# A change to a kernel

A Trainium2 kernel in raw Bass. Each change is traced through the code before it is run; then its result is given, and at the end why.

## The inputs

From the reference program:

~~~python
D_MODEL = 1024
BATCH = 1
SEQ = 1024
DEPTH = 2
DEC_BATCH = 8
DEC_SEQ = 4
PAST_LEN = 8192
PAGE_SIZE = 128
N_EVEN = (DEPTH + 1) // 2
N_ODD = DEPTH // 2
EPS = 1e-6
A_CH = 256
A_CONV = 31
B_HEAD_DIM = 64
B_HPG = 4
B_WINDOWS = (128, 512, 2048)
B_DILATIONS = (1, 4, 16)
B_GROUPS = 3
B_HEADS = B_GROUPS * B_HPG
B_SUB_WINDOW = 128
B_BLOCK = 128
N_BUCKETS = 32
MAX_DISTANCE = 2048
C_CH = 512
C_CONV = 3
D_CH = 512
D_GROUPS = 4
D_GROUP_CH = D_CH // D_GROUPS
D_CHUNK = 128
FFN_HIDDEN = -(-8 * D_MODEL // (3 * 256)) * 256
E_IN = 2 * A_CH + 3 * B_HEADS * B_HEAD_DIM
E_OUT_IN = A_CH + B_HPG * B_HEAD_DIM
O_IN = 3 * C_CH + 2 * D_CH
O_OUT_IN = C_CH + D_CH
kernel_name = "hybrid_confconv_dilattn_shortconv_gmlp_step"
~~~

The reference program's inputs, by name, type and shape:

~~~text
x_prompt: float32 [1, 1024, 1024]
x_sample: float32 [8, 4, 1024]
c_prompt: float32 [1, 1024]
c_sample: float32 [8, 1024]
state_a_conv: float32 [1, 8, 30, 256]
cache_b_kv0: float32 [1, 8, 128, 2, 4, 64]
cache_b_kv1: float32 [1, 8, 512, 2, 4, 64]
cache_b_kv2: float32 [1, 8, 2048, 2, 4, 64]
state_c_conv: float32 [1, 8, 2, 512]
rel_bias_table: float32 [32, 12]
ada_w: float32 [2, 1024, 6144]
ada_b: float32 [2, 6144]
norm_mix_g: float32 [2, 1024]
norm_ffn_g: float32 [2, 1024]
ffn_w_gate_up: float32 [2, 1024, 5632]
ffn_w_down: float32 [2, 2816, 1024]
final_norm_g: float32 [1024]
e_w_in: float32 [1, 1024, 2816]
a_conv_w: float32 [1, 31, 256]
a_conv_b: float32 [1, 256]
a_ln_g: float32 [1, 256]
a_ln_b: float32 [1, 256]
e_w_out: float32 [1, 512, 1024]
o_w_in: float32 [1, 1024, 2560]
c_conv_w: float32 [1, 3, 512]
c_conv_b: float32 [1, 512]
d_ln_g: float32 [1, 512]
d_ln_b: float32 [1, 512]
d_spatial_w: float32 [1, 4, 128, 128]
d_spatial_b: float32 [1, 4, 128]
o_w_out: float32 [1, 1024, 1024]
~~~

## The kernel

This version passes the check below. Parts that the changes do not touch are left out, as marked.

~~~python
from contextlib import ExitStack
from dataclasses import dataclass
import numpy as np
import concourse.bass as bass
from concourse import mybir
F32 = mybir.dt.float32
F32R = mybir.dt.float32r
ALU = mybir.AluOpType
ACT = mybir.ActivationFunctionType
AX_X = mybir.AxisListType.X
P = 128
D_MODEL = 1024
KT = D_MODEL // P
SEQ = 1024
NB, NS = 8, 4
S_TOK = NB * NS
TOK = SEQ + S_TOK
# ... lines 18 to 23 left out
C_CONV = 3
FFN = 2816
GROUPS = FFN // 256
N_BUCKETS, MAX_DISTANCE = 32, 2048
EPS = 1e-6
MASKED = -1e30
# ... lines 30 to 35 stand in the diff
    n = np.maximum(np.asarray(dist, dtype=np.int64), 0)
# ... lines 37 to 40 left out
def shape_constants():
    ident = np.eye(P, dtype=np.float32)
    rel = 255 - np.arange(REL)
    ok = (rel >= 0) & (rel <= P)
    prompt = np.zeros((N_BUCKETS + 1, 3, REL), np.float32)
# ... lines 46 to 48 left out
    onehot = np.zeros((N_BUCKETS, 6, 160), np.float32)
    mask = np.zeros((P, 3, 160), np.float32)
    steps = np.zeros((P, NS), np.float32)
# ... lines 52 to 57 left out
        onehot[t5_bucket(dist), s, np.arange(160)] = 1.0
    for g in (1, 2):
        dist = np.concatenate([(P - j) * DILATIONS[g], np.zeros(S_TOK, np.int64)])
        onehot[t5_bucket(dist), 3 + g, np.arange(160)] = 1.0
    mask[:, 0, :P] = np.where(j[None, :] >= row_s[:, None], 0.0, MASKED)
# ... lines 63 to 73 stand in the diff
    weights: str = ""
    col: int = 0
    role: str = ""
    layer: int = 0
    gate: int = 0
    src: str = ""
    slot: int = 0
# ... lines 81 to 86 stand in the diff
    nt: int = 0
    taps: tuple = ()
    k: int = 0
    k_tiles: list = None
    vec: int = 0
    c: int = 0
    ext: int = 0
    rel: int = 0
    rels: int = 0
    x: int = 0
    v: int = 0
    new: int = 0
    qk: object = None
    tr: dict = None
    pv: object = None
    kt: int = 0
    rows: int = 0
    tp: int = 0
    tn: int = 0
    tok: int = 0
    out: int = 0
# ... lines 108 to 144 stand in the diff
        for j, role in enumerate("qkv"):
            dense("project", "e_w_in", 2 + 3 * j + g, role=role, g=g)
# ... lines 147 to 168 stand in the diff
                      tp=take("misc"), tn=take("misc"), pv=take("big")))
    items.append(Item("combine", big=take("big", 2)))
    dense("down", "e_w_out", 1, layer=0, gate=2, src="mid", slot=1, ready=2)
# ... lines 172 to 178 stand in the diff
    norm(1, 0)
    items.append(Item("c_load"))
# ... lines 181 to 196 left out
    for j in range(2):
        dense("down", "o_w_out", 2 + j, layer=1, gate=2, src="h", slot=j, ready=5 + j)
# ... lines 199 to 216 stand in the diff
    base = (nc.sbuf_base + 31) // 32 * 32
    top = [base]
    TILE4 = TOK * 4
    def region(nbytes):
        top[0] += nbytes
        return top[0] - nbytes
# ... lines 223 to 229 stand in the diff
    def keep(name, shape, dt=F32):
        size = (int(np.prod(shape[1:])) * 4 + 31) // 32 * 32
        small[0] += size
        return at(name, small[0] - size, shape, dt)
# ... lines 234 to 238 left out
    w_raw = [at(f"w_raw{s}", R_W + 8192 * s, [P, 2048]) for s in range(NRAW)]
    w_hi = [at(f"w_hi{s}", R_W + 8192 * (2 + s), [P, 2048], F32R) for s in range(2)]
    w_lo = [at(f"w_lo{s}", R_W + 8192 * (4 + s), [P, 2048], F32R) for s in range(2)]
# ... lines 242 to 250 stand in the diff
    q_new = at("q_new", small[0] - 2048, [P, 3, 2, S_TOK])
    k_new = at("k_new", small[0] - 2048 + 768, [P, 3, 2, S_TOK])
# ... lines 253 to 259 left out
    x_tok = at("x_tok", R_MH, [P, 8, D_MODEL])
    xs_tok = at("xs_tok", R_T, [S_TOK, D_MODEL])
# ... lines 262 to 268 left out
    oh_s = at("oh_s", R_HH + 12800, [N_BUCKETS, 6, 160])
    mask_s = at("mask_s", R_HH + 16640, [P, 3, 160])
# ... lines 271 to 276 stand in the diff
    conv_a = at("conv_a", R_MH + 2 * TILE4, [P, 2, TOK])
    sig = at("sig", R_ML + 2 * TILE4, [P, 2, TOK])
# ... lines 279 to 296 left out
    den_s = at("den_s", R_T + 14848, [P, 4])
# ... lines 298 to 304 stand in the diff
    wsT = at("wsT", R_ML + 2 * TILE4 + 2048, [P, 4, P])
# ... lines 306 to 317 left out
    with ExitStack() as ctx:
        ps = ctx.enter_context(nc.psum_tensor("ps", [P, 8, 512], F32))
        def big(t):
            return ps[:, 3 * (t % 2):3 * (t % 2) + 3, :]
        def misc(q):
            return ps[:, 6 + q % 2, :]
        def sem(name):
            return ctx.enter_context(nc.semaphore(name))
        in_loaded, x_loaded, tabs_loaded = sem("in_loaded"), sem("x_loaded"), sem("tabs_loaded")
        raw_loaded = [sem(f"raw_loaded{s}") for s in range(NRAW)]
        w_hi_done, w_lo_done = sem("w_hi_done"), sem("w_lo_done")
        x_done = sem("x_done")
        big_ready, misc_ready = sem("big_ready"), sem("misc_ready")
        big_free = [sem(f"big_free{s}") for s in range(2)]
        misc_free = [sem(f"misc_free{s}") for s in range(2)]
        act_link, dve_link, pool_link = sem("act_link"), sem("dve_link"), sem("pool_link")
        c_silu, consts_made, tab_made, rel_made = sem("c_silu"), sem("consts_made"), sem("tab_made"), sem("rel_made")
        rel_stored, x_stored, x_back = sem("rel_stored"), sem("x_stored"), sem("x_back")
# ... lines 336 to 344 left out
        bias_loaded, bias_fixed, k_stored, kv_stored = (
            sem("bias_loaded"), sem("bias_fixed"), sem("k_stored"), sem("kv_stored"))
# ... lines 347 to 356 left out
        def big_evacuated(e, t):
            e.wait_ge(big_free[t % 2], t // 2 + 1)
        def misc_evacuated(e, q):
            e.wait_ge(misc_free[q % 2], q // 2 + 1)
        def in_blocks(dst, tile, do):
            do(dst[:, 0:2 * BLK].rearrange("p (b n) -> p b n", b=2), tile[:, 0:2, 0:BLK])
# ... lines 363 to 381 stand in the diff
        def steps(i, first, per_turn):
            return first if i is None else i * per_turn + first
# ... lines 384 to 396 left out
        def _(sp):
            def as_project(w):
                return w.rearrange("p (k n) -> p k n", k=KT)
            def as_down(w):
# ... lines 401 to 412 stand in the diff
                row = 0
                for name in names:
# ... lines 415 to 420 left out
                    sp.dma_start(vrow[row:row + k, set_, :], flat.rearrange("(r n) -> r n", n=P)).then_inc(in_loaded, 16)
# ... lines 422 to 450 stand in the diff
                                    .then_inc(raw_loaded[r % NRAW], 16)
                            else:
# ... lines 453 to 459 stand in the diff
                        kv, b = divmod(c, NB)
                        if 3 <= c < NB + 3:
                            sp.wait_ge(misc_ready, smp.kt + 5 * (c - 3) + 5)
                        elif c >= NB + 3:
                            sp.wait_ge(v_used, c - 3 - NB + 1)
# ... lines 465 to 490 left out
        def _(act):
            link = [0]
            def own(ins):
                link[0] += 1
# ... lines 495 to 525 stand in the diff
                        act.activation(tmp[:, 2, :] if k == 0 else nt[:, k, :], x[:, k, :], ACT.Square).then_inc(sq_made, 1)
# ... lines 527 to 538 left out
                    if it.kind == "final":
                        for m in range(1, 9, 2):
                            t = it.out + m
                            act.wait_ge(big_ready, t + 1)
# ... lines 543 to 549 stand in the diff
                        if it.role == "a_gate":
# ... lines 551 to 571 left out
                        elif it.role == "c_out":
# ... lines 573 to 579 stand in the diff
                        act.wait_ge(misc_ready, it.misc + m + 1)
                        act.activation(st_out[0:n, m:m + w // 256, :].rearrange("p a n -> p (a n)"),
                                       misc(it.misc + m)[0:n, 0:w], ACT.Copy).then_inc(misc_free[(it.misc + m) % 2], 1)
# ... lines 583 to 612 left out
                elif it.kind == "attend":
                    g = it.g
                    def store(j):
# ... lines 616 to 624 left out
                        else:
# ... lines 626 to 632 stand in the diff
                            act.wait_ge(misc_ready, it.tr[j] + 1)
                            act.activation(pt[:, j % 2, 0:w], misc(it.tr[j])[:, 0:w], ACT.Copy)\
                                .then_inc(misc_free[it.tr[j] % 2], 1)
# ... lines 636 to 645 left out
                elif it.kind == "ln":
                    nt_, C, first = it.nt, it.nt * P, 0 if it.which == "a" else 2
# ... lines 648 to 686 left out
                elif it.kind == "ffn":
                    first = 2 * GROUPS * it.layer
# ... lines 689 to 701 left out
                    with act.Fori(0, PAIRS) as i:
                        for k in range(2):
                            v0 = u + 2 + 3 * k
# ... lines 705 to 711 stand in the diff
                        act.wait_ge(cst_stored, 32)
# ... lines 713 to 733 left out
        def _(dve):
            link = [0]
            def own(ins):
                link[0] += 1
                ins.then_inc(dve_link, 1)
                dve.wait_ge(dve_link, link[0])
# ... lines 740 to 749 left out
            def low(dst, hi, src):
                return dve.tensor_tensor(dst, src, hi.bitcast(F32), ALU.subtract)
            for it in plan:
                if it.kind == "setup":
# ... lines 754 to 757 left out
# ... lines 758 to 774 stand in the diff
                        dve.tensor_copy(rel_rep[:, n, 0:REL], misc(q)[:, 0:REL]).then_inc(misc_free[q % 2], 1)
                    for n in range(2):
# ... lines 777 to 782 left out
                        if n == 1:
# ... lines 784 to 790 stand in the diff
                    dve.tensor_tensor(mod[:, 6 * layer + cb // 4, 2 * (cb % 4):2 * (cb % 4) + 2, :],
                                      misc(it.misc)[:, 0:18].rearrange("p (m c) -> p m c", m=2),
                                      vecs[:, col:col + 2].unsqueeze(2).to_broadcast([P, 2, 9]), ALU.add)\
                        .then_inc(misc_free[it.misc % 2], 1)
                elif it.kind in ("norm", "final"):
# ... lines 796 to 801 left out
# ... lines 802 to 810 stand in the diff
                    big_evacuated(dve, it.big)
# ... lines 812 to 819 stand in the diff
# ... lines 820 to 885 left out
                elif it.kind in ("conv", "c_conv"):
# ... lines 887 to 901 left out
                    for k in taps:
                        for m in range(2):
                            w = vecs[:, w0 + width * k + col + m:w0 + width * k + col + m + 1]
                            for sample in range(2):
# ... lines 906 to 911 left out
                                else:
                                    dve.wait_ge(done, before - 4 + 2 * m + sample + 1)
                                    ins = dve.scalar_tensor_tensor(dst, src, w, dst, ALU.mult, ALU.add)
                                ins.then_inc(done, 1)
                        before += 4
                elif it.kind == "tokens":
# ... lines 918 to 921 left out
                    for sb in range(8):
                        q = it.v + sb
                        dve.wait_ge(misc_ready, q + 1)
                        dve.tensor_copy(v_tok[:, sb, :], misc(q)[:, 0:256]).then_inc(misc_free[q % 2], 1)
                    dve.wait_ge(misc_ready, it.new + 1)
                    dve.tensor_copy(kv_rows.rearrange("p k c -> p (k c)"), misc(it.new)[0:S_TOK, :])\
# ... lines 928 to 939 stand in the diff
                            s = sc[:, i % 2, 0:2 * nk].rearrange("p (h k) -> p h k", h=2)
                            dve.wait_ge(misc_ready, q + 1)
                            ins = dve.tensor_tensor(s, misc(q)[:, 0:2 * nk].rearrange("p (h k) -> p h k", h=2),
                                                    bias[:, 2 * a:2 * a + 2, 256 - nk:256], ALU.add)
                            ins.then_inc(misc_free[q % 2], 1)
                            misc_evacuated(dve, q)
# ... lines 946 to 952 stand in the diff
                elif it.kind == "ln":
                    C, first = it.nt * P, 0 if it.which == "a" else 2
# ... lines 955 to 962 left out
                    for m in range(1, it.nt):
                        ins = dve.tensor_tensor(s, v[:, 0, :] if m == 1 else s, v[:, m, :], ALU.add)
# ... lines 965 to 968 left out
                    for m in range(it.nt):
                        ins = dve.scalar_tensor_tensor(blocks(v[:, m, :]), big(it.big)[:, :, 0:BLK], -float(D_MODEL // C),
# ... lines 971 to 1034 left out
                elif it.kind == "combine":
                    rows = nat.rearrange("p g n a c -> p g (n a) c")
                    C = comb
# ... lines 1038 to 1040 left out
                    for g in range(3):
                        ins = dve.tensor_tensor(C[:, 1 + g], C[:, 0], rows[:, g, :, 130:132], ALU.subtract)
# ... lines 1043 to 1140 left out
        def _(pool):
            link = [0]
            def own(ins):
                link[0] += 1
                ins.then_inc(pool_link, 1)
                pool.wait_ge(pool_link, link[0])
# ... lines 1147 to 1153 stand in the diff
                pool.wait_ge(w_lo_done, splits[0])
# ... lines 1155 to 1162 left out
            for it in plan:
                if it.kind == "setup":
                    pool.dma_start(tab, A["rel_bias_table"]).then_inc(tabs_loaded, 16)
                    pool.dma_start(oh_p, A["rel_prompt"]).then_inc(tabs_loaded, 16)
                    pool.dma_start(oh_s, A["rel_sample"]).then_inc(tabs_loaded, 16)
                    pool.dma_start(mask_s, A["mask_sample"]).then_inc(tabs_loaded, 16)
# ... lines 1169 to 1176 stand in the diff
# ... lines 1177 to 1181 left out
# ... lines 1182 to 1188 stand in the diff
                    pool.wait_ge(scales_made, n + 1)
                    for k in range(KT + 1):
# ... lines 1191 to 1196 left out
                        if k:
                            pool.wait_ge(nhi_made, 8 * n + k)
# ... lines 1199 to 1205 stand in the diff
                        moved[0] += 1
                elif it.kind == "tokens":
# ... lines 1208 to 1213 left out
                    pool.dma_start(bias, src).then_inc(bias_loaded, 16)
                    if g == 2:
                        pool.wait_ge(bias_loaded, 48)
                        splits_done()
                        pool.memset(bias[64:128, :, 128:192], MASKED).then_inc(bias_fixed, 1)
                elif it.kind == "x_back":
# ... lines 1220 to 1225 stand in the diff
                elif it.kind == "sample":
                    pool.wait_ge(big_ready, by_role["v", 2].big + 2)
# ... lines 1228 to 1238 left out
                elif it.kind == "ffn":
                    u = it.unit
                    split_lo(u + 1)
                    split_lo(u + 2)
# ... lines 1243 to 1249 stand in the diff
                elif it.kind == "d_load":
                    pool.wait_ge(big_ready, by_role["d_v", 0].big + 1)
                    pool.dma_start(ws_raw, A["d_spatial_w"][0].rearrange("g i j -> i g j")).then_inc(d_loaded, 16)
# ... lines 1253 to 1262 left out
        def _(pe):
            def big_slot(t, i=None):
                if t >= 2:
                    pe.wait_ge(big_free[t % 2], steps(i, t // 2, 12))
            def misc_slot(q):
                if q >= 2:
                    pe.wait_ge(misc_free[q % 2], q // 2)
# ... lines 1270 to 1280 left out
            def project(u, t, i=None, first=None):
                pe.wait_ge(w_lo_done, steps(i, u + 1, 6))
                halves = [w[u % 2].rearrange("p (k n) -> p k n", k=KT) for w in (w_hi, w_lo)]
# ... lines 1284 to 1286 left out
            def down(u, t, x_hi, x_lo, i=None):
                pe.wait_ge(w_lo_done, steps(i, u + 1, 6))
                halves = [w[u % 2].rearrange("p (k n) -> p k n", k=2) for w in (w_hi, w_lo)]
                for m in range(KT):
                    dense_tile(t + m, 2, lambda s, k: halves[s][:, k, m * P:m * P + P], x_hi, x_lo, i)
            def mean(t, src):
                big_slot(t)
                for b in range(3):
                    mm = pe.matmul(big(t)[:, b, 0:BLK], mean_w, src[:, b * BLK:b * BLK + BLK], start=True, stop=True)
# ... lines 1296 to 1302 stand in the diff
                        mm = pe.transpose(misc(it.vec)[:, col:col + n], vrow[0:n, set_, :], ident[0:n, 0:n])
# ... lines 1304 to 1311 left out
                    for m in range(2):
                        for half in range(2):
                            at_ = 240 * m + 120 * half
# ... lines 1315 to 1328 stand in the diff
                        misc_slot(q)
                        pe.matmul(misc(q)[:, 0:REL], tab_b[:, n, :], oh_p[:, n // HPG, :], start=True, stop=True)\
                            .then_inc(misc_ready, 1)
                    for n in range(2):
                        q = it.rels + n
                        misc_slot(q)
                        for s in range(3):
                            mm = pe.matmul(misc(q)[:, 160 * s:160 * s + 160],
                                           tab_s[:, max(0, 3 * n + s - 3)].rearrange("k h t -> k (h t)"),
# ... lines 1338 to 1351 stand in the diff
                    mean(it.big, tmp[:, 2, :])
                    if it.kind == "final":
                        pe.wait_ge(y_scaled, KT)
# ... lines 1355 to 1384 left out
                elif it.kind == "tokens":
# ... lines 1386 to 1399 left out
                    for n, sb in enumerate(it.k_tiles):
                        misc_slot(it.k + n)
                        for m in range(2):
                            mm = pe.transpose(misc(it.k + n)[:, m * P:m * P + P], qkv[:, 2 + m, sb * P:sb * P + P], ident)
# ... lines 1404 to 1410 stand in the diff
                            for h in range(2):
# ... lines 1412 to 1418 left out
                        if 0 <= i - 1 < 16:
                            j, n, q = i - 1, key_tiles(g, (i - 1) // 2), it.tr[i - 1]
                            pe.wait_ge(exp_done, 16 * g + j + 1)
                            misc_slot(q)
# ... lines 1423 to 1429 stand in the diff
                            misc_slot(q)
# ... lines 1431 to 1586 left out
    arrays, A, O = {}, {}, {}
# ... lines 1588 to 1590 left out
        A[name] = nc.dram_tensor(f"in_{name}", a.shape, mybir.dt.from_np(a.dtype), kind="ExternalInput").ap()
# ... lines 1592 to 1596 left out
~~~

## The check

Each version is built for the chip and then run in the instruction-level simulator with its race detector on. The run must end, and the outputs must be finite and agree with the reference within bounds. A version can fail by a data race, a semaphore race, a deadlock, NaN or inf, wrong values, a read of memory that it has not written, or a refusal by the build. The simulator fills memory that was never written with NaN and refuses most reads of bytes that still belong to an earlier tile. The race detector takes semaphore waits and drains, with what follows from them, as order. Queue order serves between TensorE's matmuls and transposes, except in the row-tile case below; on another engine it does not order a compute instruction's write after an earlier compute instruction's read, whatever the distance. It also counts as data races, when nothing orders them, two engines on one PSUM bank and 32-partition quadrant, reads included; two matmuls from different row tiles of one tiling mode into one bank and quadrant; and two Pool instructions in which different Q7 cores both read or both write the same 16 partitions, the cores being counted from each operand's start partition. A wait on an engine's compute instruction covers its earlier compute instructions. Most reads of SBUF or PSUM bytes last written under another tensor's name are refused, padding included.

## Change 1, to the kernel above

~~~diff
--- before.py
+++ after.py
@@ -30,6 +30,7 @@
 REL = 383
 EXT_A = A_CONV - 1
 EXT_C = C_CONV - 1
+ADA_UNITS = 2 * 6 * D_MODEL // 256
 V_ADA, V_MIX, V_FFN, V_FIN, V_AW, V_AB, V_ALG, V_ALB, V_CW, V_CB, V_DLG, V_DLB, V_ALL = (
     0, 96, 112, 128, 136, 198, 200, 202, 204, 216, 220, 224, 228)
 def t5_bucket(dist):
@@ -63,11 +64,11 @@
     mask[:, 0, P:] = np.where((col_b[None] == row_b[:, None]) & (col_s[None] <= row_s[:, None]), 0.0, MASKED)
     own = (col_b[None] == row_b[:, None]) & (col_s[None] == row_s[:, None])
     mask[:, 1:, P:] = np.where(own, 0.0, MASKED)[:, None]
-    return {"ident": ident, "rel_prompt": prompt, "rel_sample": onehot, "mask_sample": mask, "row_step": steps}
+    return {"ident": ident, "rel_prompt": prompt, "rel_sample": onehot, "mask_sample": mask, "row_step": steps,
+            "pair_sum": np.tile(np.eye(9, dtype=np.float32), (2, 1))}
 @dataclass(eq=False)
 class Item:
     kind: str
-    raw: int = None
     unit: int = None
     big: int = None
     misc: int = None
@@ -81,6 +82,7 @@
     ready: int = 0
     first: int = None
     g: int = None
+    i: int = 0
     j: int = None
     n: int = 0
     which: object = 0
@@ -108,37 +110,37 @@
 def key_tiles(g, sb):
     return 2 if (g == 0 and sb > 0) or (g == 1 and sb % 2 == 1) else 1
 def make_plan():
-    n = {"raw": 0, "unit": 0, "big": 0, "misc": 0, "norm": 0}
+    n = {"unit": 0, "big": 0, "misc": 0, "norm": 0}
     def take(what, count=1):
         n[what] += count
         return n[what] - count
     items = []
-    ada_next = [0]
-    waiting = []
-    def load_waiting():
-        while waiting:
-            waiting.pop(0).raw = take("raw")
-    def ada(count):
-        for _ in range(count):
-            if ada_next[0] < 48:
-                items.append(Item("ada", k=ada_next[0], raw=None, misc=take("misc")))
-                waiting.append(items[-1])
-                ada_next[0] += 1
+    ada_units, ada_open = [], []
+    def ada_out():
+        while ada_open:
+            items.append(Item("ada_out", k=ada_open.pop().k, misc=take("misc")))
+    def ada():
+        ada_out()
+        if len(ada_units) < ADA_UNITS:
+            ada_units.append(Item("ada", k=len(ada_units), unit=take("unit"), misc=take("misc")))
+            ada_open.append(ada_units[-1])
+            items.append(ada_units[-1])
     def dense(kind, weights, col, **kw):
-        items.append(Item(kind, weights=weights, col=col, raw=take("raw"), unit=take("unit"),
+        items.append(Item(kind, weights=weights, col=col, unit=take("unit"),
                           big=take("big", 2 if kind == "project" else 8), **kw))
-        load_waiting()
-    items.append(Item("setup", vec=take("misc"), c=take("misc"), ext=take("misc"), rel=take("misc", 12),
-                      rels=take("misc", 2), x=take("big", KT)))
-    ada(8)
-    load_waiting()
+    items.append(Item("setup", vec=take("misc"), c=take("misc"), ext=take("misc")))
+    for k in range(KT):
+        ada()
+        items.append(Item("x_in", k=k, x=take("big")))
+    ada_out()
+    items.append(Item("rel", rel=take("misc", 12), rels=take("misc", 2)))
     def norm(layer, which):
         items.append(Item("norm", layer=layer, which=which, n=take("norm"), big=take("big")))
     norm(0, 0)
     dense("project", "e_w_in", 1, role="a_gate", first=0)
-    ada(4)
+    ada()
     dense("project", "e_w_in", 0, role="a_lin")
-    ada(4)
+    ada()
     items.append(Item("a_state", misc=take("misc", 2)))
     tap = 0
     for g in range(3):
@@ -147,22 +149,26 @@
             if tap < A_CONV:
                 items.append(Item("conv", taps=(tap, min(A_CONV, tap + 4))))
                 tap += 4
-            ada(4)
+            ada()
         k_tiles = {0: [7], 1: [1, 3, 5, 7], 2: list(range(8))}[g]
         items.append(Item("tokens", g=g, v=take("misc", 8), new=take("misc"), k_tiles=k_tiles,
                           k=take("misc", len(k_tiles))))
         if g == 2:
             items.append(Item("ln", which="a", nt=2, big=take("big", 2)))
         qk, tr, pv = {}, {}, {}
-        for i in range(16 + 2):
+        for i in range(16 + 3):
+            if i % 2 == 0:
+                ada()
             if i < 16:
                 qk[i] = take("misc")
             if 0 <= i - 1 < 16:
                 tr[i - 1] = take("misc")
             if 0 <= i - 2 < 16:
                 pv[i - 2] = take("misc")
-        items.append(Item("attend", g=g, qk=qk, tr=tr, pv=pv))
-    ada(48)
+            items.append(Item("attend", g=g, i=i, qk=qk, tr=tr, pv=pv))
+    while len(ada_units) < ADA_UNITS:
+        ada()
+    ada_out()
     items.append(Item("x_back"))
     dense("down", "e_w_out", 0, layer=0, gate=2, src="mid", slot=0, ready=1)
     items.append(Item("sample", new=take("misc"), qk=take("big"), kt=take("misc", 8 * 5), rows=take("misc"),
@@ -172,7 +178,7 @@
     items.append(Item("gate_sample", layer=0, gate=2))
     def ffn(layer):
         norm(layer, 1)
-        items.append(Item("ffn", layer=layer, first=n["norm"] - 1, raw=take("raw", 3 * GROUPS),
+        items.append(Item("ffn", layer=layer, first=n["norm"] - 1,
                           unit=take("unit", 3 * GROUPS), big=take("big", 12 * GROUPS)))
         items.append(Item("gate_sample", layer=layer, gate=5))
     ffn(0)
@@ -199,18 +205,9 @@
     items.append(Item("gate_sample", layer=1, gate=2))
     ffn(1)
     items.append(Item("final", n=take("norm"), big=take("big"), out=take("big", 9)))
-    user = {}
-    for it in items:
-        if it.kind == "ada":
-            user[it.raw] = ("misc", it.misc)
-        elif it.kind in ("project", "down"):
-            user[it.raw] = ("unit", it.unit)
-        elif it.kind == "ffn":
-            for i in range(3 * GROUPS):
-                user[it.raw + i] = ("unit", it.unit + i)
-    return items, user, n
+    return items
 def build_trunk(nc: bass.Bass, A: dict, O: dict):
-    plan, raw_user, totals = make_plan()
+    plan = make_plan()
     NRAW = 2
     def align(n):
         return (n + 31) // 32 * 32
@@ -223,7 +220,7 @@
     R_X, R_HH, R_HL = region(KT * TILE4), region(KT * TILE4), region(KT * TILE4)
     R_MH, R_ML = region(4 * TILE4), region(4 * TILE4)
     R_W = region(6 * 8192)
-    R_T = region(17152)
+    R_T = region(KT * TILE4 // 2)
     def at(name, off, shape, dt=F32):
         return nc.alloc_sbuf_tensor_at(name, shape, dt, offset=off)[:]
     small = [top[0]]
@@ -242,9 +239,11 @@
     tmp = at("tmp", R_T, [P, 4, TOK])
     ident = keep("ident_sb", [P, P])
     mean_w = keep("mean_w", [P, P])
-    eps = keep("eps", [P, 1])
+    eps = keep("eps", [P, 16])
+    pair_sum = at("pair_sum_sb", small[0] - 64 + 4, [18, 9])
     vecs = keep("vecs", [P, V_ALL])
-    csT = keep("csT", [P, KT, 9])
+    cs = keep("cs", [P, KT, 2, 9], F32R)
+    small_cs = small[0] - 576
     mod = keep("mod", [P, 12, KT, 9])
     acc_s = keep("acc_s", [P, KT, S_TOK])
     new_qk = keep("new_qk", [P, 512])
@@ -271,6 +270,7 @@
     row_step = at("row_step", R_HH + 18560, [P, NS])
     bias_s0 = at("bias_s0", R_HH + 18592, [P, 3, 160])
     tab_s = at("tab_s", R_HH + 20512, [N_BUCKETS, 3, HPG, S_TOK])
+    ada_rows = [at("ada_rows0", R_HH + 25600, [18, 256]), at("ada_rows1", R_X + 32768, [18, 256])]
     rel_rep = at("rel_rep", R_HL, [P, 12, 384])
     qkv = at("qkv", R_X, [P, 6, SEQ])
     v_tok = at("v_tok", R_X + 24576, [P, 8, 256])
@@ -298,7 +298,7 @@
     nat = at("nat", R_HL, [P, 3, 8, 2, 132])
     comb = at("comb", R_HL + 25344, [P, 8, 16, 2])
     cext_p = at("cext_p", R_T + 2 * TILE4, [P, 2, EXT_C + SEQ])
-    cext_s = at("cext_s", R_T + 2 * TILE4 + align(2 * (EXT_C + SEQ) * 4), [P, 2, NB, EXT_C + NS])
+    cext_s = at("cext_s", small_cs, [P, 2, NB, EXT_C + NS])
     u_fm = at("u_fm", R_MH, [P, 4, TOK])
     ln_t = at("ln_t", R_ML, [P, 2, TOK])
     ws_raw = at("ws_raw", R_ML + 2 * TILE4, [P, 4, P])
@@ -363,19 +363,22 @@
             return do(dst[:, 2 * BLK:TOK], tile[:, 2, 0:BLK])
         def blocks(ap):
             return ap.rearrange("p (b n) -> p b n", b=3)
-        unit_raw, unit_big = {}, {}
+        unit_end = {}
         for it in plan:
-            if it.kind in ("project", "down"):
-                unit_raw[it.unit], unit_big[it.unit] = it.raw, it.big
+            if it.kind == "ada":
+                unit_end[it.unit] = (misc_ready, it.misc + 1)
+            elif it.kind in ("project", "down"):
+                unit_end[it.unit] = (big_ready, it.big + (2 if it.kind == "project" else 8))
             elif it.kind == "ffn":
-                for n in range(3 * GROUPS):
-                    unit_raw[it.unit + n] = it.raw + n
-                unit_big[it.unit], unit_big[it.unit + 1] = it.big, it.big + 2
+                unit_end[it.unit], unit_end[it.unit + 1] = (big_ready, it.big + 2), (big_ready, it.big + 4)
                 for g in range(1, GROUPS + 1):
-                    for n, t in enumerate((0, 2, 4) if g < GROUPS else (0,)):
-                        unit_big[it.unit + 3 * g - 1 + n] = it.big + 4 + 12 * (g - 1) + t
+                    for n, t in enumerate((2, 4, 12) if g < GROUPS else (8,)):
+                        unit_end[it.unit + 3 * g - 1 + n] = (big_ready, it.big + 4 + 12 * (g - 1) + t)
         attends = [it for it in plan if it.kind == "attend"]
         dense_items = [it for it in plan if it.kind in ("project", "down")]
+        ada_outs = [it for it in plan if it.kind == "ada_out"]
+        x_tiles = [it.x for it in plan if it.kind == "x_in"]
+        ada_misc = {it.k: it.misc for it in plan if it.kind == "ada"}
         by_role = {(it.role, it.j or it.g or 0): it for it in dense_items if it.kind == "project"}
         K_STORES = (2, 4, 8)
         PAIRS = (GROUPS - 1) // 2
@@ -401,12 +404,12 @@
                 return w.rearrange("p (k n) -> p k n", k=2)
             def load_raw(r, view, src):
                 if r >= NRAW:
-                    kind, number = raw_user[r - NRAW]
-                    sp.wait_ge(w_lo_done if kind == "unit" else misc_ready, number + 1)
+                    sp.wait_ge(w_lo_done, r - NRAW + 1)
                 sp.dma_start(view(w_raw[r % NRAW]), src).then_inc(raw_loaded[r % NRAW], 16)
             def columns(w, c):
                 return w.rearrange("(k p) n -> p k n", p=P)[:, :, 256 * c:256 * c + 256]
             sp.dma_start(ident, A["ident"]).then_inc(in_loaded, 16)
+            sp.dma_start(pair_sum, A["pair_sum"]).then_inc(in_loaded, 16)
             for set_, names in enumerate((
                     ("ada_b",), ("norm_mix_g", "norm_ffn_g", "final_norm_g"),
                     ("a_conv_w", "a_conv_b", "a_ln_g", "a_ln_b", "c_conv_w", "c_conv_b", "d_ln_g", "d_ln_b"))):
@@ -422,29 +425,30 @@
                     row += k
             sp.dma_start(c_rows[0:1, :], A["c_prompt"]).then_inc(in_loaded, 16)
             sp.dma_start(c_rows[1:9, :], A["c_sample"]).then_inc(in_loaded, 16)
-            for n in range(8):
-                sp.dma_start(x_tok[:, n, :], A["x_prompt"][0, n * P:(n + 1) * P, :]).then_inc(x_loaded, 16)
-            sp.dma_start(xs_tok, A["x_sample"].rearrange("b s d -> (b s) d")).then_inc(x_loaded, 16)
-            loads = sorted((it for it in plan if it.raw is not None), key=lambda it: it.raw)
+            loads = sorted((it for it in plan if it.unit is not None), key=lambda it: it.unit)
             smp = next(it for it in plan if it.kind == "sample")
             last_before_sample = next(it for it in dense_items if it.weights == "e_w_out" and it.col == 1)
             for it in loads:
+                if it.unit == 1:
+                    for n in range(8):
+                        sp.dma_start(x_tok[:, n, :], A["x_prompt"][0, n * P:(n + 1) * P, :]).then_inc(x_loaded, 16)
+                    sp.dma_start(xs_tok, A["x_sample"].rearrange("b s d -> (b s) d")).then_inc(x_loaded, 16)
                 if it.kind == "ada":
                     layer, cb = divmod(it.k, 24)
-                    load_raw(it.raw, as_project, columns(A["ada_w"][layer], cb))
+                    load_raw(it.unit, as_project, columns(A["ada_w"][layer], cb))
                 elif it.kind == "project":
-                    load_raw(it.raw, as_project, columns(A[it.weights][0], it.col))
+                    load_raw(it.unit, as_project, columns(A[it.weights][0], it.col))
                 elif it.kind == "down":
-                    load_raw(it.raw, as_down, A[it.weights][0][256 * it.col:256 * it.col + 256, :]
+                    load_raw(it.unit, as_down, A[it.weights][0][256 * it.col:256 * it.col + 256, :]
                              .rearrange("(k p) n -> p k n", p=P))
                 elif it.kind == "ffn":
                     up = A["ffn_w_gate_up"][it.layer].rearrange("(k p) n -> p k n", p=P)
                     down = A["ffn_w_down"][it.layer].rearrange("(k p) n -> p k n", p=P)
-                    load_raw(it.raw, as_project, up[:, :, 0:256])
-                    load_raw(it.raw + 1, as_project, up[:, :, FFN:FFN + 256])
+                    load_raw(it.unit, as_project, up[:, :, 0:256])
+                    load_raw(it.unit + 1, as_project, up[:, :, FFN:FFN + 256])
                     with sp.Fori(0, PAIRS) as i:
                         for n in range(6):
-                            r, k = it.raw + 2 + n, n // 3
+                            r, k = it.unit + 2 + n, n // 3
                             sp.wait_ge(w_lo_done, i * 6 + (it.unit + 3 + n - NRAW))
                             if n % 3 == 2:
                                 sp.dma_start(as_down(w_raw[r % NRAW]), down[:, bass.ds(i * 4 + 2 * k, 2), :])\
@@ -453,7 +457,7 @@
                                 col = i * 512 + (256 * (1 + k) + (FFN if n % 3 else 0))
                                 sp.dma_start(as_project(w_raw[r % NRAW]), up[:, :, bass.ds(col, 256)])\
                                     .then_inc(raw_loaded[r % NRAW], 16)
-                    load_raw(it.raw + 3 * GROUPS - 1, as_down, down[:, 2 * GROUPS - 2:2 * GROUPS, :])
+                    load_raw(it.unit + 3 * GROUPS - 1, as_down, down[:, 2 * GROUPS - 2:2 * GROUPS, :])
                 if it is last_before_sample:
                     sp.wait_ge(big_ready, by_role["v", 2].big + 2)
                     for c in range(2 * NB):
@@ -495,31 +499,35 @@
                 ins.then_inc(act_link, 1)
                 act.wait_ge(act_link, link[0])
             def split_hi(u, i=None, raw_turn=0):
-                r = unit_raw[u]
-                act.wait_ge(raw_loaded[r % NRAW], steps(i, 16 * (r // NRAW + 1), 16 * 6 // NRAW))
+                act.wait_ge(raw_loaded[u % NRAW], steps(i, 16 * (u // NRAW + 1), 16 * 6 // NRAW))
                 if u >= 2:
-                    act.wait_ge(big_ready, steps(i, unit_big[u - 1], 24))
-                act.activation(w_hi[u % 2], w_raw[r % NRAW], ACT.Copy).then_inc(w_hi_done, 1)
+                    act.wait_ge(unit_end[u - 2][0], steps(i, unit_end[u - 2][1], 24))
+                act.activation(w_hi[u % 2], w_raw[u % NRAW], ACT.Copy).then_inc(w_hi_done, 1)
             def evacuate(t, func, dst, i=None, **kw):
                 act.wait_ge(big_ready, steps(i, t + 1, 24))
                 return act.activation(blocks(dst), big(t)[:, :, 0:BLK], func, **kw).then_inc(big_free[t % 2], 1)
             for it in plan:
                 if it.kind == "setup":
-                    act.wait_ge(in_loaded, 16 * 15)
+                    act.wait_ge(in_loaded, 16 * 16)
                     act.activation(c_rows, c_rows, ACT.Silu).then_inc(c_silu, 1)
-                    for k in range(KT):
-                        if k % 2 == 0:
-                            continue
-                        act.wait_ge(big_ready, it.x + k + 1)
-                        act.activation(x[:, k, 0:SEQ].rearrange("p (b n) -> p b n", b=2), big(it.x + k)[:, 0:2, :], ACT.Copy)
-                        act.activation(x[:, k, SEQ:TOK], big(it.x + k)[:, 2, 0:S_TOK], ACT.Copy)\
-                            .then_inc(big_free[(it.x + k) % 2], 1)
+                    split_hi(0)
+                elif it.kind == "ada":
+                    split_hi(it.unit + 1)
+                    if it.k == 8:
+                        act.wait_ge(x_stored, 16)
+                    act.wait_ge(misc_ready, it.misc + 1)
+                    act.activation(ada_rows[it.k >= 8], misc(it.misc)[0:18, 0:256], ACT.Copy)\
+                        .then_inc(misc_free[it.misc % 2], 1)
+                elif it.kind == "x_in" and it.k % 2:
+                    act.wait_ge(big_ready, it.x + 1)
+                    act.activation(x[:, it.k, 0:SEQ].rearrange("p (b n) -> p b n", b=2), big(it.x)[:, 0:2, :], ACT.Copy)
+                    act.activation(x[:, it.k, SEQ:TOK], big(it.x)[:, 2, 0:S_TOK], ACT.Copy)\
+                        .then_inc(big_free[it.x % 2], 1)
                 elif it.kind in ("norm", "final"):
                     n = it.n
                     if n == 0:
-                        split_hi(0)
-                        for k in range(KT):
-                            big_evacuated(act, plan[0].x + k)
+                        for t in x_tiles:
+                            big_evacuated(act, t)
                     else:
                         act.wait_ge(x_done, n)
                     for k in range(KT):
@@ -543,7 +551,7 @@
                             act.activation(y_rows[:, m, :].rearrange("p (b n) -> p b n", b=2), big(t)[:, 0:2, :], ACT.Copy)\
                                 .then_inc(big_free[t % 2], 1)
                 elif it.kind == "project":
-                    if it.unit + 1 in unit_raw:
+                    if it.unit + 1 in unit_end:
                         split_hi(it.unit + 1)
                     for m in range(2):
                         t = it.big + m
@@ -573,7 +581,7 @@
                             big_evacuated(act, t)
                             act.activation(mid_hi[:, it.j, m, :], tmp[:, m, :], ACT.Copy).then_inc(mixed_hi, 1)
                 elif it.kind == "down":
-                    if it.unit + 1 in unit_raw:
+                    if it.unit + 1 in unit_end:
                         split_hi(it.unit + 1)
                 elif it.kind == "a_state":
                     for m, (n, w) in enumerate(((EXT_A, 256), (120, 512))):
@@ -626,7 +634,7 @@
                             for r in range(2):
                                 act.dma_start(rows.rearrange("(i r) c -> r i c", r=16)[2 * sb + r], src[64 * r:64 * r + 64, :])\
                                     .then_inc(o_stored[step % 4], 16)
-                    for i in range(16 + 3):
+                    for i in (it.i,):
                         if 0 <= i - 1 < 16:
                             j = i - 1
                             w = 256 * key_tiles(g, j // 2)
@@ -705,7 +713,7 @@
                             split_hi(v0 + 1, i)
                             hidden(1 + k, it.big + 4 + 12 * k, i, lambda: split_hi(v0 + 2, i))
                             split_hi(v0 + 3, i)
-                    if u + 3 * GROUPS in unit_raw:
+                    if u + 3 * GROUPS in unit_end:
                         split_hi(u + 3 * GROUPS)
                 elif it.kind == "c_conv":
                     if it.j:
@@ -758,17 +766,20 @@
                     dve.wait_ge(misc_ready, it.vec + 1)
                     dve.tensor_copy(vecs, misc(it.vec)[:, 0:V_ALL]).then_inc(misc_free[it.vec % 2], 1)
                     dve.wait_ge(misc_ready, it.c + 1)
-                    dve.tensor_copy(csT.rearrange("p k c -> p (k c)"), misc(it.c)[:, 0:9 * KT]).then_inc(misc_free[it.c % 2], 1)
+                    c_tile = misc(it.c)[:, 0:9 * KT].rearrange("p (k c) -> p k c", k=KT)
+                    own(dve.tensor_copy(cs[:, :, 0, :], c_tile))
+                    low(cs[:, :, 1, :], cs[:, :, 0, :], c_tile).then_inc(misc_free[it.c % 2], 1)
                     dve.wait_ge(tabs_loaded, 16 * 6)
                     dve.wait_ge(misc_ready, it.ext + 1)
                     own(dve.tensor_copy(st_fm, misc(it.ext)[:, 0:2 * NB * EXT_A]))
                     dve.tensor_copy(tab_s, tab.rearrange("k (g h) -> k g h", g=3).unsqueeze(3)
                                     .to_broadcast([N_BUCKETS, 3, HPG, S_TOK])).then_inc(misc_free[it.ext % 2], 1)
                     dve.tensor_copy(tab_b[0:N_BUCKETS], tab.unsqueeze(2).to_broadcast([N_BUCKETS, 12, P])).then_inc(tab_made, 1)
-                    for k in range(0, KT, 2):
-                        dve.wait_ge(big_ready, it.x + k + 1)
-                        dve.tensor_copy(x[:, k, 0:SEQ].rearrange("p (b n) -> p b n", b=2), big(it.x + k)[:, 0:2, :])
-                        dve.tensor_copy(x[:, k, SEQ:TOK], big(it.x + k)[:, 2, 0:S_TOK]).then_inc(big_free[(it.x + k) % 2], 1)
+                elif it.kind == "x_in" and it.k % 2 == 0:
+                    dve.wait_ge(big_ready, it.x + 1)
+                    dve.tensor_copy(x[:, it.k, 0:SEQ].rearrange("p (b n) -> p b n", b=2), big(it.x)[:, 0:2, :])
+                    dve.tensor_copy(x[:, it.k, SEQ:TOK], big(it.x)[:, 2, 0:S_TOK]).then_inc(big_free[it.x % 2], 1)
+                elif it.kind == "rel":
                     for n in range(12):
                         q = it.rel + n
                         dve.wait_ge(misc_ready, q + 1)
@@ -784,7 +795,7 @@
                             own(dve.tensor_tensor(bias_s0[:, 1:3, :], misc(q)[:, 160:480].rearrange("p (g n) -> p g n", g=2),
                                                   mask_s[:, 1:3, :], ALU.add))
                         dve.engine_nop().then_inc(misc_free[q % 2], 1)
-                elif it.kind == "ada":
+                elif it.kind == "ada_out":
                     layer, cb = divmod(it.k, 24)
                     dve.wait_ge(misc_ready, it.misc + 1)
                     col = V_ADA + 48 * layer + 2 * cb
@@ -802,9 +813,7 @@
                     if not final:
                         c = 6 * it.layer + 3 * it.which + 1
                         g0 = (V_FFN if it.which else V_MIX) + 8 * it.layer
-                        ada_last = [a for a in plan if a.kind == "ada" and a.k // 4 == c][-1]
-                        misc_evacuated(dve, ada_last.misc)
-                        misc_evacuated(dve, ada_last.misc - 1)
+                        misc_evacuated(dve, ada_outs[4 * c + 3].misc)
                         dve.scalar_tensor_tensor(mod[:, c, :, :], mod[:, c, :, :], 1.0,
                                                  vecs[:, g0:g0 + KT].unsqueeze(2).to_broadcast([P, KT, 9]), ALU.add, ALU.mult)\
                             .then_inc(scales_made, 1)
@@ -812,8 +821,8 @@
                     dve.reciprocal(total, root).then_inc(rs_made, 1)
                     dve.wait_ge(rs_made, n + 1)
                     if n == 0:
-                        for k in range(KT):
-                            big_evacuated(dve, plan[0].x + k)
+                        for t in x_tiles:
+                            big_evacuated(dve, t)
                         dve.wait_ge(rel_stored, 32)
                     def scaled(k):
                         dve.tensor_tensor(nt[:, k, :], x[:, k, :], total, ALU.mult).then_inc(xn_made, 1)
@@ -928,12 +937,13 @@
                         .then_inc(misc_free[it.new % 2], 1)
                 elif it.kind == "attend":
                     g = it.g
-                    dve.wait_ge(k_stored, 16 * K_STORES[g])
-                    if g == 2:
-                        dve.wait_ge(bias_fixed, 1)
-                    else:
-                        dve.wait_ge(bias_loaded, 16 * (g + 1))
-                    for i in range(16 + 2):
+                    if it.i == 0:
+                        dve.wait_ge(k_stored, 16 * K_STORES[g])
+                        if g == 2:
+                            dve.wait_ge(bias_fixed, 1)
+                        else:
+                            dve.wait_ge(bias_loaded, 16 * (g + 1))
+                    for i in (it.i,):
                         if i < 16:
                             step, a, n = 16 * g + i, i % 2, key_tiles(g, i // 2)
                             nk, q = P * n, it.qk[i]
@@ -946,7 +956,7 @@
                             if step >= 4:
                                 dve.wait_ge(o_stored[step % 4], o_stores(step - 4))
                             dve.tensor_reduce(o_rows[:, step % 4, 130:132], s, AX_X, ALU.max, negate=True).then_inc(sc_max, 1)
-                        if i >= 2:
+                        if 2 <= i < 18:
                             step, q = 16 * g + i - 2, it.pv[i - 2]
                             dve.wait_ge(misc_ready, q + 1)
                             dve.tensor_copy(o_rows[:, step % 4, 0:128], misc(q)[:, 0:128]).then_inc(misc_free[q % 2], 1)
@@ -1147,7 +1157,7 @@
             splits = [0]
             def split_lo(u, i=None):
                 pool.wait_ge(w_hi_done, steps(i, u + 1, 6))
-                pool.tensor_tensor(w_lo[u % 2], w_raw[unit_raw[u] % NRAW], w_hi[u % 2].bitcast(F32), ALU.subtract)\
+                pool.tensor_tensor(w_lo[u % 2], w_raw[u % NRAW], w_hi[u % 2].bitcast(F32), ALU.subtract)\
                     .then_inc(w_lo_done, 1)
                 splits[0] = u + 1
             def splits_done():
@@ -1169,8 +1179,12 @@
                     pool.dma_start(row_step, A["row_step"]).then_inc(tabs_loaded, 16)
                     pool.dma_start(st_rows, A["state_a_conv"][0].rearrange("(h b) t c -> (b t) h c", h=2))\
                         .then_inc(tabs_loaded, 16)
-                    for k in range(KT):
-                        big_evacuated(pool, it.x + k)
+                    split_lo(0)
+                elif it.kind == "ada":
+                    split_lo(it.unit + 1)
+                elif it.kind == "rel":
+                    for t in x_tiles:
+                        big_evacuated(pool, t)
                     pool.dma_start(d_x, x.rearrange("p k n -> p (k n)")).then_inc(x_stored, 16)
                     misc_evacuated(pool, it.rel + 11)
                     misc_evacuated(pool, it.rel + 10)
@@ -1182,7 +1196,6 @@
                 elif it.kind == "norm":
                     n, c = it.n, 6 * it.layer + 3 * it.which
                     if n == 0:
-                        split_lo(0)
                         pool.wait_ge(rel_stored, 32)
                     if n == 3:
                         pool.wait_ge(vd_stored, 16)
@@ -1199,7 +1212,7 @@
                             pool.tensor_tensor(h_lo[:, k - 1, :], nt[:, k - 1, :], h_hi[:, k - 1, :].bitcast(F32),
                                                ALU.subtract).then_inc(h_ready, 1)
                 elif it.kind in ("project", "down"):
-                    if it.unit + 1 in unit_raw:
+                    if it.unit + 1 in unit_end:
                         split_lo(it.unit + 1)
                     if it.kind == "project" and it.weights == "o_w_in" and moved[0] < NB:
                         move_caches(moved[0])
@@ -1220,6 +1233,7 @@
                     last = attends[-1]
                     misc_evacuated(pool, last.pv[15])
                     misc_evacuated(pool, last.pv[14])
+                    misc_evacuated(pool, ada_outs[-1].misc)
                     pool.wait_ge(x_stored, 16)
                     pool.wait_ge(k_stored, 16 * K_STORES[2])
                     pool.dma_start(x.rearrange("p k n -> p (k n)"), d_x).then_inc(x_back, 16)
@@ -1243,7 +1257,7 @@
                     with pool.Fori(0, PAIRS) as i:
                         for n in range(6):
                             split_lo(u + 3 + n, i)
-                    if u + 3 * GROUPS in unit_raw:
+                    if u + 3 * GROUPS in unit_end:
                         split_lo(u + 3 * GROUPS)
                 elif it.kind == "c_load":
                     pool.dma_start(cst_rows, A["state_c_conv"][0].rearrange("b t c -> (b t) c")).then_inc(c_loaded, 16)
@@ -1296,7 +1310,7 @@
                 mm.then_inc(big_ready, 1)
             for it in plan:
                 if it.kind == "setup":
-                    pe.wait_ge(in_loaded, 16 * 15)
+                    pe.wait_ge(in_loaded, 16 * 16)
                     pe.wait_ge(consts_made, 1)
                     col = 0
                     for set_, n in enumerate((V_MIX, V_AW - V_MIX, V_ALL - V_AW)):
@@ -1315,14 +1329,15 @@
                             mm = pe.transpose(misc(it.ext)[:, at_:at_ + 120], st_rows[0:120, half, m * P:m * P + P],
                                               ident[0:120, 0:120])
                     mm.then_inc(misc_ready, 1)
+                elif it.kind == "x_in":
+                    k, t = it.k, it.x
                     pe.wait_ge(x_loaded, 16 * 9)
-                    for k in range(KT):
-                        t = it.x + k
-                        big_slot(t)
-                        for n in range(8):
-                            pe.transpose(big(t)[:, n // 4, (n % 4) * P:(n % 4) * P + P], x_tok[:, n, k * P:k * P + P], ident)
-                        pe.transpose(big(t)[:, 2, 0:S_TOK], xs_tok[:, k * P:k * P + P], ident[0:S_TOK, 0:S_TOK])\
-                            .then_inc(big_ready, 1)
+                    big_slot(t)
+                    for n in range(8):
+                        pe.transpose(big(t)[:, n // 4, (n % 4) * P:(n % 4) * P + P], x_tok[:, n, k * P:k * P + P], ident)
+                    pe.transpose(big(t)[:, 2, 0:S_TOK], xs_tok[:, k * P:k * P + P], ident[0:S_TOK, 0:S_TOK])\
+                        .then_inc(big_ready, 1)
+                elif it.kind == "rel":
                     pe.wait_ge(tab_made, 1)
                     for n in range(12):
                         q = it.rel + n
@@ -1338,14 +1353,22 @@
                                            oh_s[:, 3 * n + s, :], start=True, stop=True)
                         mm.then_inc(misc_ready, 1)
                 elif it.kind == "ada":
-                    r = it.raw
-                    pe.wait_ge(raw_loaded[r % NRAW], 16 * (r // NRAW + 1))
+                    pe.wait_ge(w_lo_done, it.unit + 1)
                     misc_slot(it.misc)
-                    w = w_raw[r % NRAW].rearrange("p (k n) -> p k n", k=KT)
+                    halves = [w[it.unit % 2].rearrange("p (k n) -> p k n", k=KT) for w in (w_hi, w_lo)]
+                    for k in range(KT):
+                        pe.matmul(misc(it.misc)[0:18, 0:256], cs[:, k].rearrange("p a c -> p (a c)"), halves[0][:, k, :],
+                                  start=(k == 0), stop=False, skip_group_check=True)
+                    for k in range(KT):
+                        mm = pe.matmul(misc(it.misc)[0:9, 0:256], cs[:, k, 0, :], halves[1][:, k, :],
+                                       start=False, stop=(k == KT - 1), skip_group_check=True)
+                    mm.then_inc(misc_ready, 1)
+                elif it.kind == "ada_out":
+                    misc_evacuated(pe, ada_misc[it.k])
+                    misc_slot(it.misc)
                     for m in range(2):
-                        for k in range(KT):
-                            mm = pe.matmul(misc(it.misc)[:, 9 * m:9 * m + 9], w[:, k, m * P:m * P + P], csT[:, k, :],
-                                           start=(k == 0), stop=(k == KT - 1))
+                        mm = pe.matmul(misc(it.misc)[:, 9 * m:9 * m + 9], ada_rows[it.k >= 8][:, m * P:m * P + P], pair_sum,
+                                       start=True, stop=True)
                     mm.then_inc(misc_ready, 1)
                 elif it.kind in ("norm", "final"):
                     pe.wait_ge(sq_summed, 7 * (it.n + 1))
@@ -1404,7 +1427,7 @@
                         mm.then_inc(misc_ready, 1)
                 elif it.kind == "attend":
                     g = it.g
-                    for i in range(16 + 2):
+                    for i in (it.i,):
                         if i < 16:
                             sb, a, n, q = i // 2, i % 2, key_tiles(g, i // 2), it.qk[i]
                             misc_slot(q)
@@ -1423,7 +1446,7 @@
                             for c in range(2 * n):
                                 mm = pe.transpose(misc(q)[:, c * P:c * P + P], sc[:, j % 2, c * P:c * P + P], ident)
                             mm.then_inc(misc_ready, 1)
-                        if i >= 2:
+                        if 2 <= i < 18:
                             j, n, q = i - 2, key_tiles(g, (i - 2) // 2), it.pv[i - 2]
                             sb, a = j // 2, j % 2
                             misc_evacuated(pe, it.tr[j])
~~~

### Trace

1. The diff in order.
- Constants: ADA_UNITS = 2·6·1024/256 = 48, and a new input `pair_sum` [18,9].
- Plan: `raw` is dropped, each ada takes a unit and a misc tile, `ada_out` takes a second misc tile, and setup is divided into `x_in` and `rel`. Attend is one item per i.
- Memory: R_T 17152 to 16896, eps [P,16] with `pair_sum` 4 bytes inside, `cs` F32R replacing csT, `ada_rows` in R_HH and R_X, `cext_s` over cs.
- `unit_end` replaces `unit_raw` and `unit_big`.
- SP: one more in_loaded DMA, and x loads before unit 1.
- ACT, DVE, Pool, PE: ada splitting, row evacuation, the pair-sum matmul, divided setup, and per-i attention. Pool's x_back gains one wait.

2. Plan counts. Setup takes misc 0, 1, 2. In the first loop ada k takes 3+2k and ada_out k takes 4+2k, so ada 7 is 17 and its output is 18. rel is 19..30 and rels 31, 32. Later calls: 2 after the a projections, 9 in the q/k/v loops, and 10 even i (0..18) in each of three groups. That makes 8+2+9+30 = 49 calls for 48 units; the last only emits ada_out 47. None is left open.

3. Weight slots. Load r waits `w_lo_done >= r-1`, so unit r-2 has been split. Pool's split waited on w_hi_done, which covers ACT's read too. split_hi(2) waits misc_ready ≥ 4, the end of ada 0; split_hi(8) waits the end of ada 6, misc_ready ≥ 16. Pool writes w_lo[u%2] after w_hi_done u+1 and inherits that order. Each `raw_loaded` slot has one DMA in flight at a time.

4. FFN. Units u and u+1 end at big+2 and big+4. For g=1, units u+2, u+3, u+4 end at big+6, big+8, big+16. At i=1, splitting u+9 needs u+7 finished: big+28. The code waits unit_end[u+1]+24 = big+28. A middle trip, i=3, gives big+76, again the down of the preceding group. After the loop, unit u+31 ends at big+4+108+12 = big+124, before the final down at big+132. SP's loop waits unit+1+n for load unit+2+n, which is r-1. These counts hold.

5. Is cs complete before PE reads it? DVE writes cs hi under `own`, then cs lo, which increments misc_free[1]. Ada 0 is misc 3, and `misc_slot` waits misc_free[1] ≥ 1. That is the cs-lo increment, and the earlier DVE copy is covered. The subtraction has one PSUM input.

6. Ada arithmetic. The first 8 matmuls write 18 rows by 256 columns: cs_hi·w_hi and cs_lo·w_hi. The next 8 add cs_hi·w_lo into rows 0..8. By the Trainium skill's PSUM page, a matmul without first_mm adds where the bits are set, and they are set for those columns. All groups are sequential within one bank. Only lo·lo is dropped. Then ada_rows.T @ pair_sum adds rows c and c+9, giving [128,9] for each m. Output m=1 starts a group that clears bits, but the m=0 data stays and nothing more accumulates on it. The 18 columns are 1152 bytes into DVE's old [m,c] read as before.

   Correction to the last figure: 18 fp32 columns are 72 bytes; DVE reads `misc[:,0:18]`, exactly those.

7. ada_rows reuse. PE waits for ada's evacuation before ada_out reads. ACT's next write waits misc_ready ≥ next ada+1; PE issues that ada after ada_out, so its completion covers the earlier read. Rows 0 occupies R_HH+25600..26624; tab_s ends at 22048. Rows 1 occupies R_X+32768..33792, exactly after v_tok and at the region end.

8. Does rows 1 destroy x too early? k=8 comes after norm 0 and a_gate. ACT waits `x_stored` 16. Its misc_ready wait follows a_gate's matmuls, which need the normalised h, so DVE's reads of x[7] are finished. x_back now waits ada_out 47's evacuation, which follows PE's last read of rows 1, then reloads all of x.

9. Misc ring under attention. For even i the order is ada_out, ada, qk[i], tr[i-1], pv[i-2] in plan and PE alike. ACT frees ada and tr; DVE frees ada_out, qk, pv. Middle trip i=8: ACT first splits, then evacuates ada, then handles tr[7], whose exp precedes it. Neither side waits on a later item. At i=18 DVE and PE have nothing to do under their guards, and ACT has its final store. At i=0 the DVE k_stored and bias waits still run.

10. Is `attends` now indexed wrongly? It has 57 entries instead of 3. The printed use `attends[-1]` still has the shared g=2 dictionaries. Pool's bias wait in `tokens` lies in lines 1208 to 1213, left out; the text shows no index by group.

11. Norm waits. c=1 uses ada_outs[7], misc 18; c=4 uses ada_outs[19]; c=7 uses ada_outs[31]. Each is the last quarter of its c, and DVE's earlier outputs are included. Pool, ACT and DVE all wait on the eight x_tiles.

12. Memory. `cs` is 8·2·9·4 = 576 bytes, a multiple of 32; cext_s needs 384. In R_T, tmp ends at 16896, cext_p at 8448+8208 = 16656, den_s at 14864. Growth is -256+32+288 = 64 bytes; the total cannot be formed because some `keep` calls are left out. cs is read last by ada 47, and cext_s belongs to layer 1, behind the whole layer 0 chain.

13. Can eps's initialisation overwrite pair_sum? pair_sum takes bytes 4..40 of eps's 64. A fill of the whole eps tensor would race with the DMA; a fill or bias use of column 0 touches bytes 0..4 only. The fill and uses are left out, so neither reading is proved. PE waits in_loaded 16·16 for the new load; the printed waiters in ACT and PE are both updated from 15.

14. Setup interleave. PE ada 0 needs w_lo_done 1: SP loads unit 0 first, ACT splits after Silu, Pool splits after its setup DMAs. x loads sit between units 0 and 1 and wait for nothing. x_in 0 goes to DVE, x_in 1 to ACT, with separate big slots. rel then waits tab_made as before.

15. Weighing. No printed line yields a failure. The riskiest new access is ACT's write of rows 1 over x, closed by `act.wait_ge(x_stored, 16)` with the misc_ready chain, and by the new wait at x_back. The remaining doubt is in unprinted uses of eps and `attends`. The forecast is a pass.

Verdict before the run: it passes the check (chance of passing: 68 in 100).

### Result

The version was refused by the build.

~~~text
AssertionError: SBUF tensor pair_sum_sb_64 offset=218756 not aligned to 32
  line 1617, in kernel: build_trunk(nc, A, O)
  line 243, in build_trunk: pair_sum = at("pair_sum_sb", small[0] - 64 + 4, [18, 9])
  line 225, in at: return nc.alloc_sbuf_tensor_at(name, shape, dt, offset=off)[:]
~~~

## Trying a fix

The message refuses `pair_sum_sb_64`: offset 218756 is not aligned to 32. `keep` rounds every size to 32, so the 64-byte `eps` starts at 218752, a multiple of 32. The added line `pair_sum = at("pair_sum_sb", small[0] - 64 + 4, [18, 9])` starts 4 bytes later. An allocation at byte 32 would be aligned, but its 36 bytes would overrun `eps` by 4. A repair must keep both values in the 64 bytes without a second allocation. Slices of one tensor do that, and limit a whole-`eps` fill to column 0; a separate `keep` costs 32 bytes more. The other new `at` offsets are multiples of 32. Likely also, unprinted code indexes `attends` by group, as step 10 feared; one entry per group preserves that meaning.

~~~diff
--- before.py
+++ after.py
@@ -240,6 +240,7 @@
     ident = keep("ident_sb", [P, P])
     mean_w = keep("mean_w", [P, P])
-    eps = keep("eps", [P, 16])
-    pair_sum = at("pair_sum_sb", small[0] - 64 + 4, [18, 9])
+    eps_pair = keep("eps", [P, 16])
+    eps = eps_pair[:, 0:1]
+    pair_sum = eps_pair[0:18, 1:10]
     vecs = keep("vecs", [P, V_ALL])
     cs = keep("cs", [P, KT, 2, 9], F32R)
@@ -375,5 +376,5 @@
                     for n, t in enumerate((2, 4, 12) if g < GROUPS else (8,)):
                         unit_end[it.unit + 3 * g - 1 + n] = (big_ready, it.big + 4 + 12 * (g - 1) + t)
-        attends = [it for it in plan if it.kind == "attend"]
+        attends = [it for it in plan if it.kind == "attend" and it.i == 0]
         dense_items = [it for it in plan if it.kind in ("project", "down")]
         ada_outs = [it for it in plan if it.kind == "ada_out"]
~~~

Only the aligned 64-byte tensor is allocated, and both views start at multiples of 4 bytes. The fill of `eps` and the DMA of `pair_sum` touch disjoint bytes of one name, and no space is added. `attends[-1]` still holds the shared dictionaries of group 2. The refusal came early in the build, so the total space, unprinted overlays on the weight buffers and the F32R matmuls remain untested. A pass is more likely than not. Chance of passing: 70 in 100.

The patched version failed with a data race.

~~~text
RaceCondition: Serialization hazard (Pool instruction with Q7 core 0 writing SBUF partitions 64-79 then Pool instruction with Q7 core 4 writing SBUF partitions 64-79): the earlier instruction is Pool instruction #93 and engine Pool is only synchronized with Pool instructions through #91 when the current instruction issues; two Q7 cores both reading, or both writing, the same 16 SBUF partitions at the same time can corrupt data and hang the Pool engine (seen on trn2 hardware). Make the Pool engine wait for the earlier instruction's completion before it issues the current one.
Earlier instruction:
I-4112 :  PL Memset wait:S[w_lo_done]>=51 out=[dt.float32@bias_104_set+65664:[[1024, 64], [256, 4], [1, 64]]] mode=Const constant=4048155338  update:S[bias_fixed]++1
Current instruction:
[cut]
~~~

### A second try, on top of the first

The first fault is gone: the build no longer refuses `pair_sum`, and a Pool hazard that it hid now shows. Pool #93 is the memset of `bias[64:128]`. Cores count from its start partition, so core 0 writes partitions 64-79. The later instruction, cut in the message, writes them with core 4, hence starts at partition 0: likely `split_lo` in the new Pool `ada` branch, first in group 2's attention. `w_lo_done >= 51` orders the memset only after earlier splits; nothing makes Pool wait for the memset. Before the change Pool's next printed item was `x_back`, whose `last.pv` waits follow DVE's `bias_fixed` wait. A repair must supply Pool's own wait on `bias_fixed`. Placed directly after the memset, it serves any later Pool instruction.

~~~diff
--- before.py
+++ after.py
@@ -1231,4 +1231,5 @@
                         splits_done()
                         pool.memset(bias[64:128, :, 128:192], MASKED).then_inc(bias_fixed, 1)
+                        pool.wait_ge(bias_fixed, 1)
                 elif it.kind == "x_back":
                     last = attends[-1]
~~~

The memset's completion makes `bias_fixed` 1, so the added wait closes the hazard before the next Pool instruction. The memset needs only waits already passed, so the wait cannot deadlock, and no count or space changes. The run stopped at group 2, so the later adas, `x_back`, `cext_s` over `cs` and the FFN counts remain unchecked by it. The traced orders there hold, so a pass is likely but not sure. Chance of passing: 77 in 100.

The patched version passed the check.

The run confirms the added wait, but the patched version was not run on a chip. Both faults are cured; Pool can no longer overlap the memset with its next instruction. The first try's "must keep both values in the 64 bytes" is false: an aligned tensor of its own would also meet the alignment rule, where 32 more bytes fit. The second try's "A repair must supply Pool's own wait on `bias_fixed`" is too strict: any wait by Pool that covers the memset's completion would do, for example on a DVE count that comes after DVE's wait on `bias_fixed`. The message's line for the later Pool instruction is cut, so that it is a `split_lo` is read from the plan and the printed Pool branches. The `attends` filter was a guess at left-out lines.

## Why change 1 failed

The deciding rule is the allocator's own, taken from its message: a tensor placed as `at` places it here must start at a multiple of 32. The SBUF page of the Trainium skill asks only that an operand start at a multiple of its element size, which a slice inside an aligned tensor meets. Before the change each tensor made by `keep` started where the rounded sizes put it.

The second fault has another rule: Pool's queue order does not hold one Q7 core back for another, and the cores are counted from the operand's start partition. Two Pool instructions that start at different partitions can thus write the same 16 partitions from different cores at the same time unless Pool waits for the first. That hazard is real on trn2. Before the change, by the printed Pool branches, `x_back`'s waits on DVE supplied the order.

On a chip. The build refuses this version, so no program exists and nothing reaches a chip.

The trace in hindsight. Steps 12 and 13 passed over the first fault, and step 15's "No printed line yields a failure" is false: the printed `pair_sum` line is the one that the build refuses. Step 12 checked that `cs` is a multiple of 32 bytes and added up growth, but did not test the start of the one tensor placed 4 bytes past a multiple of 32. Step 13 wrote "pair_sum takes bytes 4..40 of eps's 64" and asked only whether a fill could overwrite it.

The printed code pointed the other way: `base = (nc.sbuf_base + 31) // 32 * 32`, the rounding in `keep`, `align` returning `(n + 31) // 32 * 32`, and constant offsets such as 12800, 16640, 18592 and 20512. The `+ 4` stood alone against that pattern.

No step followed Pool from the bias memset to the `split_lo` that change 1 puts before the attention of group 2. Step 9 followed the misc ring there, and step 10 looked at Pool's wait before the bias load, not at what comes after the memset. The partition-64 start in `bias[64:128, :, 128:192]` was printed, and so was the rule on Q7 cores, in the check.

Step 6's "1152 bytes" was false, and its own correction to 72 bytes is right. Step 2's 49 `ada()` calls and step 12's 64 bytes of net growth hold on recounting. Step 13's worry about a fill of the whole `eps` was not run by itself; in the patched version the name `eps` covers column 0 only.

To carry over. When a change places a tensor by a hand-computed offset, in particular inside another tensor's padding, take the offset modulo 32 as this allocator demands, besides checking range, overlap and element alignment. When it puts a Pool instruction after one whose operands start at another partition, see whether different Q7 cores both read or both write the same 16 partitions, and if so look for a wait by Pool that covers the earlier one.
